# A change to a kernel

A Trainium2 kernel in Tile. Each change is traced through the code before it is run; then its result is given, and at the end why.

## The inputs

From the reference program:

~~~python
D_MODEL = 1024
BATCH = 1
SEQ = 512
DEPTH = 2
DEC_BATCH = 8
DEC_SEQ = 4
PAST_LEN = 4096
PAGE_SIZE = 128
N_MIXERS = 2
N_SSD_LAYERS = (DEPTH + 1) // 2
N_HGRN_LAYERS = DEPTH // 2
SSD_EXPAND = 2
SSD_D_INNER = SSD_EXPAND * D_MODEL
SSD_HEAD_DIM = 64
SSD_N_HEADS = SSD_D_INNER // SSD_HEAD_DIM
SSD_N_GROUPS = 4
SSD_HEADS_PER_GROUP = SSD_N_HEADS // SSD_N_GROUPS
SSD_D_STATE = 128
SSD_CONV_W = 4
SSD_GN = SSD_N_GROUPS * SSD_D_STATE
SSD_CONV_DIM = SSD_D_INNER + 2 * SSD_GN
SSD_IN_DIM = SSD_D_INNER + SSD_CONV_DIM + SSD_N_HEADS
SSD_CHUNK = 64
HGRN_EXPAND = 128
HGRN_N_HEADS = D_MODEL // HGRN_EXPAND
HGRN_DK = HGRN_EXPAND
HGRN_DV = D_MODEL // HGRN_N_HEADS
HGRN_F = HGRN_N_HEADS * HGRN_DK
HGRN_IN_DIM = 2 * HGRN_F + 2 * D_MODEL
HGRN_CHUNK = 32
LB_FLOOR = 1e-20
D_FF = 4 * D_MODEL
EPS = 1e-5
kernel_name = 'hybrid_ssd_hgrn2_decoder_step'
~~~

The reference program's inputs, by name, type and shape:

~~~text
x_prompt: float32 [1, 512, 1024]
x_sample: float32 [8, 4, 1024]
state_ssd_conv: float32 [1, 8, 3, 3072]
state_ssd_ssm: float32 [1, 8, 32, 64, 128]
state_hgrn: float32 [1, 8, 8, 128, 128]
norm_mix_w: float32 [2, 1024]
norm_mlp_w: float32 [2, 1024]
norm_f_w: float32 [1024]
ssd_w_in: float32 [1, 1024, 5152]
ssd_conv_w: float32 [1, 4, 3072]
ssd_conv_b: float32 [1, 3072]
ssd_dt_bias: float32 [1, 32]
ssd_a_log: float32 [1, 32]
ssd_d: float32 [1, 32]
ssd_norm_w: float32 [1, 2048]
ssd_w_out: float32 [1, 2048, 1024]
hgrn_w_in: float32 [1, 1024, 4096]
hgrn_lb_raw: float32 [1, 1024]
hgrn_norm_w: float32 [1, 1024]
hgrn_w_out: float32 [1, 1024, 1024]
mlp_w_up: float32 [2, 1024, 4096]
mlp_w_down: float32 [2, 4096, 1024]
~~~

## The kernel

This version passes the check below. Parts that the changes do not touch are left out, as marked.

~~~python
from contextlib import ExitStack
import numpy as np
import concourse.bass as bass
import concourse.tile as tile
from concourse import mybir
from concourse._compat import with_exitstack
F32 = mybir.dt.float32
F32R = mybir.dt.float32r
I32 = mybir.dt.int32
AF = mybir.ActivationFunctionType
ALU = mybir.AluOpType
ADD, SUB, MUL, MAX, MIN = ALU.add, ALU.subtract, ALU.mult, ALU.max, ALU.min
P = 128
D = 1024
KT = D // P
NP_ = 512
NS = 32
T = NP_ + NS
HF = T // 2
SEQS = 8
EPS = 1e-5
G = 4
def _order(text):
    seen, found = {}, []
    for x in text.split():
        n, x = (int(x[0]), x[1:]) if x[0].isdigit() else (1, x)
        for _ in range(n):
            j = seen.get(x, 0)
            seen[x] = j + 1
            found.append((x[0], int(x[1]), j))
# ... lines 31 to 37 stand in the diff
U_HGRN_IN = U_MLP + 64
U_HGRN_OUT = U_HGRN_IN + 32
U_MLP2 = U_HGRN_OUT + 8
N_UNITS = U_MLP2 + 64
SLOTS = (("p1", 0), ("p2", 1), ("n6", 3), ("q7", 4), ("n5", 6), ("p3", 9), ("q4", 12))
MLP_GROUPS = 4
def _mlp_plan(ub, last):
    plan = []
    pairs = []
# ... lines 47 to 50 left out
    for q in range(MLP_GROUPS):
# ... lines 52 to 55 left out
        else:
            pairs += [b + 2 * i for i in range(4)]
            new = slots()
            plan += new[:-2] + [part(downs[0], 0, 4), new[-2], part(downs[0], 4, 6), new[-1]]
            plan += [part(downs[1], 0, 6), part(downs[0], 6, 8), part(downs[1], 6, 8)]
        whole = last and q == MLP_GROUPS - 1
        pairs = [b + 8 + m for m in range(2, KT - 2 if whole else KT, 2)]
# ... lines 63 to 68 stand in the diff
V_D = 160
V_SSDN = 176
V_HGRNN = 192
V_LB = 200
N_VEC = 208
@with_exitstack
def trunk(ctx: ExitStack, tc: tile.TileContext, io):
    nc = tc.nc
    PS = bass.MemoryType.PSUM
    const = ctx.enter_context(tc.tile_pool(name="const", bufs=1))
    pers = ctx.enter_context(tc.tile_pool(name="pers", bufs=1))
    wraw = ctx.enter_context(tc.tile_pool(name="wraw", bufs=3))
    wcv = ctx.enter_context(tc.tile_pool(name="wcv", bufs=4))
    psb = ctx.enter_context(tc.tile_pool(name="psb", bufs=2, space=PS))
# ... lines 83 to 86 left out
    vec = const.tile([P, N_VEC], F32, name="vec")
# ... lines 88 to 93 left out
    first = [wraw.tile([P, 1024], F32, tag="raw", name=f"raw{i}") for i in range(2)]
# ... lines 95 to 101 left out
    nt = ctx.enter_context(tc.tile_pool(name="nt", bufs=2))
    cold = psm.tile([P, 512], F32, tag="mx", name="cold")
    for _ in range(3):
        nc.tensor.matmul(cold, ssq[:, :P], ssq[:, :512], start=True, stop=True)
    ready = {}
    loaded = {("u", i): t for i, t in enumerate(first)}
    state = {"load": 2, "conv": 0}
    loads = [("u", u) for u in range(U_MLP)]
    jobs = [(("u", u), u) for u in range(U_MLP)]
    def plan_mlp(ub, last):
        plan = _mlp_plan(ub, last)
        for x in plan:
            if x[0] in "ud":
                if x[0] == "u" or x[2] == 0:
                    loads.append(("u", x[1]))
                    jobs.append((("u", x[1]), len(loads) - 1))
            else:
                if x[0] == "p1":
                    loads.extend([("v", x[1]), ("u", x[1])])
                if x[0] == "q4":
                    loads.append(("a22", x[1]))
# ... lines 123 to 130 stand in the diff
    place = {key: i for i, (key, _) in enumerate(jobs)}
    mp = {}
    sp = {}
    def load_next():
        kind, u = loads[state["load"]]
        state["load"] += 1
# ... lines 137 to 151 stand in the diff
    def pinned(ins):
        tc.keep_in_program_order(ins)
    def split(raw, hi, lo, eng=None):
        nc.scalar.copy(hi, raw)
        (eng or nc.vector).tensor_tensor(lo, raw, hi.bitcast(F32), SUB)
    def conv_unit():
        if state["conv"] >= len(jobs):
            return
        (kind, u), at = jobs[state["conv"]]
# ... lines 161 to 167 stand in the diff
            if kind == "u":
                raw = loaded.pop(("u", u))
                hi = halves("whi", u)
                lo = lows.pop(u) if added(u) else halves("wlo", u)
                for a in range(2 if mp and u in by_load else 0):
                    nc.scalar.activation(lo[a], raw[:, 512 * a : 512 * a + 512], AF.Copy, scale=-1.0)
                    nc.gpsimd.dma_start(lo[a], io["W"][u][:, 512 * a : 512 * a + 512], accum_op=ADD)
                for a in range(2):
                    c = raw[:, 512 * a : 512 * a + 512]
                    if added(u) or mp and u in by_load:
                        nc.scalar.copy(hi[a], c)
                    else:
# ... lines 180 to 185 stand in the diff
    lows = {}
    def halves(tag, u):
        return [wcv.tile([P, 512], F32R, tag=tag, name=f"{tag}{u}_{a}") for a in range(2)]
    def added(u):
        return 3 < u < U_MLP and u % 3 == 0
    def added_low(u):
        raw = loaded["u", u]
        lo = sp["w"].tile([P, 1024], F32R, tag="wlo", bufs=1, name=f"wlo{u}")
        nc.scalar.activation(lo, raw, AF.Copy, scale=-1.0)
# ... lines 195 to 200 stand in the diff
        if name == "n6":
            s2 = mp["w"].tile([P, 512], F32, tag="s2", bufs=1, name=f"s2_{u}")
            nc.vector.tensor_tensor(s2, v[:, :512], a1[:, :512], ADD)
            loaded["s2", u] = s2
        if name == "q7":
            s2 = loaded["s2", u]
            nc.vector.tensor_tensor(s2, s2, a1[:, 512:], ADD)
        raw = {
            "p1": lambda: a1[:, :512], "p2": lambda: a1[:, 512:], "n6": lambda: s2, "q7": lambda: v[:, 512:],
            "n5": lambda: v[:, :512], "p3": lambda: loaded["s2", u], "q4": lambda: loaded["a22", u],
        }[name]()
        hi = wcv.tile([P, 512], F32R, tag="whi", name=f"fh{u}_{name}")
        lo = wcv.tile([P, 512], F32R, tag="wlo", name=f"fl{u}_{name}")
# ... lines 214 to 220 stand in the diff
            conv_unit()
    def take(key):
        i = place[key]
        if mp:
            ahead()
            assert state["conv"] > i
        else:
            while state["conv"] <= min(i + 1, len(jobs) - 1) and jobs[state["conv"]][0][0] == "u":
                conv_unit()
        return ready.pop(key)
    def unit(u):
        return take(("u", u))
    queues = [[], []]
    def tick():
        for q in queues:
            if q:
                q[0][1] -= 1
                while q and q[0][1] <= 0:
                    step(q)
    def step(q):
        try:
            q[0][1] += next(q[0][0])
        except StopIteration:
            left = q.pop(0)[1]
            if q:
                q[0][1] += left
    def background(gen, name, after=None, q=0, wait=1.0):
        i = len(queues[q])
        if after is not None:
            i = max([k + 1 for k, e in enumerate(queues[q]) if e[2] == after], default=0)
        queues[q].insert(i, [gen, wait if i == 0 else 0.0, name])
    def drain(name):
        for q in queues:
            while any(e[2] == name for e in q):
# ... lines 255 to 261 stand in the diff
        if run:
            order = [(k, j) for k0 in range(0, n, run) for js in ((0, 1), (2,)) for k in range(k0, min(k0 + run, n)) for j in js]
        for i, (k, j) in enumerate(order):
            oh, ol = ops[k]
            a, o = ((w[0], oh), (w[0], ol), (w[1], oh))[j]
            for h in range(2):
                nc.tensor.matmul(
# ... lines 269 to 275 stand in the diff
    def mx(name):
        return psm.tile([P, 512], F32, tag="mx", name=name)
    def v3(t):
        return t.rearrange("p (a b) -> p a b", a=2)
    def newton(ms, n, at=None):
        p = ms.shape[0]
        if at is None:
            r, t, m = (nt.tile([P, n], F32, tag=f"nw{c}", name=f"nw{c}")[:p] for c in "rtm")
        else:
            r, t, m = at
        nc.vector.tensor_scalar(r.bitcast(I32), ms.bitcast(I32), -0.5, 1597463007.0, MUL, ADD)
        nc.vector.tensor_scalar(m, ms, -0.5, None, MUL)
        for _ in range(3):
            nc.vector.tensor_tensor(t, r, r, MUL)
            nc.vector.tensor_tensor(t, t, m, MUL)
            nc.vector.scalar_tensor_tensor(r, t, 1.5, r, ADD, MUL)
        return r
# ... lines 293 to 308 left out
    def rstd_steps(scale, name, res, where, wait):
        n = T // 4
        pc = mx(f"{name}_pc")
        column_sums(pc, [ssq], n)
        rb = where.tile([P, T], F32, tag="rb", bufs=1, name=f"{name}_rb")
        r, t, m, ms = (rb[:, i * n : (i + 1) * n] for i in range(4))
        nc.vector.tensor_scalar(ms, pc[:, :n], scale, EPS, MUL, ADD)
        newton(ms, n, (r, t, m))
        yield wait
        pr = [mx(f"{name}_pr{a}") for a in range(2)]
        spread(pr, r, n)
        for a in range(2):
            nc.scalar.copy(rb[:, a * HF : (a + 1) * HF], pr[a][:, :HF])
        res.append(rb)
    def scaled_split(t, col, hi, lo):
        nc.scalar.activation(hi, t, AF.Copy, scale=col)
        nc.vector.scalar_tensor_tensor(lo, t, col, hi.bitcast(F32), MUL, SUB)
    def add_squares(t, first, name):
        if first:
            nc.scalar.activation(ssq[:, :T], t, AF.Square)
        else:
            sq = nt.tile([P, 571], F32, tag="t", name=name)[:, :T]
            nc.scalar.activation(sq, t, AF.Square)
            nc.vector.tensor_tensor(ssq[:, :T], ssq[:, :T], sq, ADD)
    uops = [None] * KT
    def new_uops(k, name):
        uops[k] = [pers.tile([P, T], F32R, tag=f"u{c}{k}", name=f"u{c}{k}_{name}") for c in "hl"]
# ... lines 336 to 342 left out
    def weighted(k):
        xw.append(pers.tile([P, T], F32, tag=f"uh{k}", name=f"xw{k}"))
# ... lines 345 to 348 left out
    def add_to_x(m, ps, then):
        with tc.high_priority():
            nc.vector.tensor_tensor(v3(x[m]), ps[:, :, :HF], v3(x[m]), ADD)
        if then is not None:
            then(m)
    def ssd(then):
        es = ExitStack()
        cp = es.enter_context(tc.tile_pool(name="s_const", bufs=1, reuse_waits="tile"))
        pool = es.enter_context(tc.tile_pool(name="s_pool", bufs=1, reuse_waits="tile"))
        p2 = es.enter_context(tc.tile_pool(name="s_p2", bufs=2, reuse_waits="tile"))
# ... lines 359 to 367 left out
        seqrow = cp.tile([P, SEQS], F32, name="seqrow")
        nc.sync.dma_start(seqrow, io["seqrow"])
        sel = cp.tile([P, NS], F32, name="sel")
# ... lines 371 to 377 left out
        vh = cp.tile([P, V_D - V_CONVB], F32, name="vh")
# ... lines 379 to 440 left out
        def z_product(u, ops=uops):
# ... lines 442 to 449 left out
        def first_gates():
# ... lines 451 to 460 left out
            background(rstd_steps(1.0 / D, "sn", res, nt, wait=2), "sn", wait=2)
            p2_ = z_product(2, xops)
            drain("sn")
# ... lines 464 to 468 left out
            drain("normed")
            background(dt_steps(pdx), "dt", wait=6)
# ... lines 471 to 688 left out
        def gated_norm(g, zs, ops):
# ... lines 690 to 699 left out
            yield from rstd_steps(1.0 / 2048, f"gn{g}", res, nt, wait=5)
# ... lines 701 to 820 left out
        def out_unit(u, g, j):
            if j == 0:
                drain(f"gate{g}")
# ... lines 824 to 830 left out
        ops = [[] for _ in range(G)]
        yr = [None] * G
        par = []
        for u, (kind, g, j) in enumerate(ORDER):
# ... lines 835 to 841 left out
    def mlp(name, plan, v0, then, last=False):
        es = ExitStack()
        pool = es.enter_context(tc.tile_pool(name=f"{name}_pool", bufs=4, reuse_waits="tile"))
        gp = es.enter_context(tc.tile_pool(name=f"{name}_g", bufs=8, reuse_waits="tile"))
        ws = es.enter_context(ExitStack())
        tp = ws.enter_context(tc.tile_pool(name=f"{name}_t", bufs=8, reuse_waits="tile"))
        mp["w"] = ws.enter_context(tc.tile_pool(name=f"{name}_w", bufs=2, reuse_waits="tile"))
        state["live"] = 2 * len(ready)
        res = []
        fops = {}
        gops = {}
        first = plan[0][1]
        sums = []
        def operands():
            yield from rstd_steps(1.0 / D, name, res, nt, wait=3)
            yield 3
            for k in range(4):
                n = []
                for j in (k, k + 4):
                    n.append(pool.tile([P, T], F32, tag="a", name=f"{name}_n{j}"))
                    nc.vector.scalar_tensor_tensor(n[-1], x[j], vec[:, v0 + j : v0 + j + 1], res[0], MUL, MUL)
                b11, b12, b21, b22 = n[0][:, :HF], n[0][:, HF:], n[1][:, :HF], n[1][:, HF:]
                bo = [gp.tile([P, HF], F32R, tag=f"b1{c}{k}", bufs=1, name=f"{name}_b1{c}{k}") for c in "hl"]
                split(b11, *bo)
                fops["p1", k] = bo
                yield 1.3
                bo = [gp.tile([P, T], F32R, tag=f"b2{c}{k}", bufs=1, name=f"{name}_b2{c}{k}") for c in "hl"]
                split(n[1], *bo)
                fops["p2", k] = [t[:, :HF] for t in bo]
                fops["p3", k] = [t[:, HF:] for t in bo]
                yield 1
                t12, t34 = (tp.tile([P, T], F32, tag=f"t{c}", name=f"{name}_t{c}{k}") for c in "hl")
                t1, t2, t3, t4 = t12[:, :HF], t12[:, HF:], t34[:, :HF], t34[:, HF:]
                nc.vector.tensor_tensor(t1, b11, b12, SUB)
                nc.vector.scalar_tensor_tensor(t2, t1, -1.0, b22, MUL, SUB)
                nc.vector.tensor_tensor(t3, b12, b22, SUB)
                nc.vector.tensor_tensor(t4, b21, t2, ADD)
                sums.append((k, t12, ("n5", "n6")))
                sums.append((k + 4, t34, ("q7", "q4")))
                yield 1.4
        def split_sums():
            for k, t, (n1, n2) in sorted(sums, key=lambda e: e[0]):
                bo = [pers.tile([P, T], F32R, tag=f"u{c}{k}", name=f"{name}_t{c}{k}") for c in "hl"]
                split(t, *bo)
                fops[n1, k % 4] = [t[:, :HF] for t in bo]
                fops[n2, k % 4] = [t[:, HF:] for t in bo]
                yield 0.5
            for i in (4, 6):
                square_forms(first + i, squares[i], squares[i + 1])
                yield 1
        background(operands(), name, wait=3)
# ... lines 893 to 911 left out
        banks = {}
# ... lines 913 to 925 left out
                th, tl = (tp.tile([P, T], F32R, tag=f"t{c}", name=f"{name}_g{c}{u}_{i}") for c in "hl")
# ... lines 927 to 931 left out
        def seventh(name_, u):
# ... lines 933 to 951 left out
            keep = {"p1": "s1", "n6": "sv", "n5": "sw"}.get(name_)
            if keep:
                with tc.high_priority():
                    d[keep] = pool.tile([P, HF], F32, tag=keep, bufs=1 + (keep == "sv"), name=f"{keep}_{u}")
                    nc.scalar.copy(d[keep], ps)
            if down:
                m = r - 8
                x1, x2 = ([x[i][:, :HF], x[i][:, HF:]] for i in (m, m + 1))
                at = {"p1": x1[0], "p2": x1[0], "p3": x1[1], "n6": x2[0], "q4": x2[0], "n5": x2[1], "q7": x2[1]}[name_]
                if keep:
                    nc.vector.tensor_tensor(at, at, d[keep], ADD if name_ == "p1" else SUB)
# ... lines 963 to 972 left out
                    nc.vector.tensor_tensor(d["p1"][:, :HF], ps, d["s1"], ADD)
                if name_ == "n5":
                    nc.vector.tensor_tensor(d["n6"][:, HF:], d["c"], d["sw"], SUB)
                if name_ == "q4":
                    nc.vector.tensor_tensor(d["n6"][:, :HF], ps, d["sv"], SUB)
# ... lines 978 to 982 left out
                g_tiles(u, d["p1"])
            if name_ == "q4":
                nc.scalar.activation(d["n6"], d["n6"], AF.Relu)
                g_tiles(u + 1, d["n6"])
                square_forms(u, d["p1"], d["n6"])
        g = {}
        acc = {}
        held = []
        for x_ in plan:
            if x_[0] == "u":
                if x_[1] == first + 7:
                    drain(name)
                    background(split_sums(), name, wait=1)
# ... lines 996 to 1004 left out
            elif x_[0] == "d":
                _, u, k0, k1, m, q = x_
                if k0 == 0:
                    acc[m] = [acc_tile(f"pd{q}_{m}"), None]
                    if last and q == MLP_GROUPS - 1 and m >= KT - 2:
                        if m == KT - 2:
                            continue
                        ops = [g[u - 8 - m + i] for i in range(8)]
# ... lines 1013 to 1022 left out
                if k1 == 8:
                    add_to_x(m, ps, then if q == MLP_GROUPS - 1 else None)
            else:
                if queues[0] and queues[0][0][2] == name:
                    drain(name)
                seventh(*x_)
        es.close()
        mp.clear()
# ... lines 1031 to 1049 stand in the diff
        mx_ = cp.tile([P, 8], F32, name="lb_max")
        nc.vector.tensor_tensor(mx_, raw, raw, MAX)
        p = cp.tile([P, 8], F32, name="lb_p")
        nc.vector.tensor_tensor(p, raw, mx_, SUB)
        nc.scalar.activation(p, p, AF.Exp)
        den = cp.tile([P, 8], F32, name="lb_den")
        nc.vector.reciprocal(den, p)
        nc.vector.tensor_tensor(p, p, den, MUL)
        lb = cp.tile([P, 8], F32, name="lb")
        nc.vector.tensor_tensor(lb, p, p, SUB)
        lbf = cp.tile([P, 8], F32, name="lbf")
        nc.vector.tensor_scalar(lbf, lb, 1e-20, None, MAX)
# ... lines 1062 to 1080 stand in the diff
            Tt = f
            s = 1
            lev = 0
            while s < P:
                pa = mx(f"pa{h}_{s}")
                if s < 32:
                    n = 2 if s == 1 else 1
                    pv4 = pa[:, : 4 * n * NS].rearrange("p (c n i) -> p c n i", n=n, i=NS)
                    for c in range(4):
                        for b in range(4):
                            bs = slice(c * P + b * NS, c * P + (b + 1) * NS)
                            nc.tensor.matmul(
                                pv4[b * NS : (b + 1) * NS, c], K[:, bs], QQ[:, 2 - n :, bs], start=True, stop=True,
                                tile_position=(0, b * NS),
                            )
                    if s <= 2:
                        o = 0 if s == 1 else 2
                        pss = pa[:NS, 256 : 256 + n * NS]
                        nc.tensor.matmul(pss, K[:, sc], QQ[:, 2 - n :, sc], start=True, stop=True)
                        nc.vector.tensor_tensor(
# ... lines 1101 to 1107 stand in the diff
                    for c in range(4):
                        for b in range(0, P, 2 * s):
                            o = c * P + b
                            nc.tensor.matmul(
                                pa[b : b + s, c * s : (c + 1) * s], K[:, o : o + s], Q[:, o + s : o + 2 * s],
                                start=True, stop=True, tile_position=(0, b),
                            )
                    for b in range(0, P, 2 * s):
                        nc.scalar.copy(att[b : b + s, :, b + s : b + 2 * s], pa[b : b + s, : 4 * s].rearrange("p (c i) -> p c i", i=s))
# ... lines 1117 to 1125 left out
                if s == 16:
                    nc.vector.tensor_tensor(
                        att.rearrange("p c (b i) -> p c b i", i=NS), ac.unsqueeze(2).to_broadcast([P, 4, 4, NS]),
                        bmask.unsqueeze(1).to_broadcast([P, 4, 4, NS]), MUL,
                    )
                if s == 2:
                    d["Ts"] = Tn[:, NP_ // 4 : T // 4]
                    nc.gpsimd.tensor_copy(
                        K[:, T:640].rearrange("p (a b) -> p a b", b=NS), K[:, sc].unsqueeze(1).to_broadcast([P, 3, NS])
                    )
                    nc.vector.tensor_tensor(sats[:, 0], sats[:, 0], sats[:, 1], ADD)
# ... lines 1137 to 1147 stand in the diff
            vz = d["vz"]
            pv = mx(f"pv{h}")
            for c in range(4):
                cs = slice(c * P, (c + 1) * P)
# ... lines 1152 to 1158 stand in the diff
            pvs = mx(f"pvs{h}")
            nc.tensor.transpose(pvs[:, :P], vr, ident)
# ... lines 1161 to 1169 stand in the diff
            d.update(vt=vt, vs=vs, vq=vq)
# ... lines 1171 to 1176 stand in the diff
            for c in range(4):
                cs = slice(c * P, (c + 1) * P)
# ... lines 1179 to 1191 stand in the diff
            S = pool.tile([P, 4, P], F32, tag="S", name=f"S{h}")
            nc.scalar.copy(S[:, 0], pS[:, :P])
# ... lines 1194 to 1200 stand in the diff
                nc.tensor.matmul(
# ... lines 1202 to 1213 stand in the diff
                nc.tensor.matmul(po[:, cs], att[:, c], vt[:, c], start=True, stop=(c == 0))
                if c > 0:
                    nc.tensor.matmul(po[:, cs], Q[:, cs], S[:, c - 1], start=False, stop=True)
# ... lines 1217 to 1244 stand in the diff
                nc.tensor.transpose(pt[:, c * P : (c + 1) * P], o2[:, c], ident)
            nc.tensor.transpose(pts[:, :NS], o2[:NS, 4], ident[:NS, :NS])
            g = d["g"]
# ... lines 1248 to 1300 stand in the diff
        ms2 = (KT - 2, KT - 1)
        for h in range(2):
            hs = slice(h * HF, (h + 1) * HF)
            sqs = []
            for m, (hi, lo), ps in zip(ms2, w, pss):
                for k, (oh, ol) in enumerate(ops):
                    for j, (a, o) in enumerate(((hi, oh), (hi, ol), (lo, oh))):
                        nc.tensor.matmul(
                            ps[:, h, :HF], block(a, k * P), o[:, hs], start=(k == 0 and j == 0), stop=(k == len(ops) - 1 and j == 2)
                        )
                sq = pool.tile([P, HF], F32, tag=f"sq{m}", name=f"sq{m}_{h}")
# ... lines 1312 to 1318 left out
            sq = sqs[1]
# ... lines 1320 to 1323 left out
            r, t, m_, ms = (rb[:, i * n : (i + 1) * n] for i in range(4))
# ... lines 1325 to 1354 left out
def _constants():
# ... lines 1356 to 1360 left out
    same = (j[:, None] // 4) == (j[None, :] // 4)
# ... lines 1362 to 1368 left out
    levels = []
# ... lines 1370 to 1395 left out
    for kind, g, j in ORDER:
# ... lines 1397 to 1412 left out
    hi = up(f["hgrn_w_in"][0])
# ... lines 1414 to 1443 left out
    io = {n: nc.dram_tensor(f"in_{n}", v.shape, mybir.dt.from_np(v.dtype), kind="ExternalInput").ap() for n, v in arrays.items()}
    for n, s in _OUT.items():
        io[n] = nc.dram_tensor(f"out_{n}", s, F32, kind="ExternalOutput").ap()
# ... lines 1447 to 1468 left out
~~~

## The check

Each version is built for the chip and then run in the instruction-level simulator with its race detector on. The run must end, and the outputs must be finite and agree with the reference within bounds. A version can fail by a data race, a semaphore race, a deadlock, NaN or inf, wrong values, a read of memory that it has not written, or a refusal by the build. The simulator fills memory that was never written with NaN and refuses most reads of bytes that still belong to an earlier tile. Tile gives a tile its slot at its first write; tiles of one tag take their slots in the order in which the code first writes them, while other ready work may be reordered; a deadlock over slots is found when the kernel is built.

## Change 1, to the kernel above

~~~diff
--- before.py
+++ after.py
@@ -31,7 +31,7 @@
     return found
 ORDER = _order("4z0 6i0 6i1 4z1 3i2 o0 i2 o0 i2 o0 i2 o0 2i3 o1 i3 o1 i3 o1 i3 o1 i3 4z2 4z3 4o2 4o3")
 PACE = (1.1, 0.9, 1.4, 0.8)
-PACE_LEVELS, PACE_STATES = 1.8, 1.6
+PACE_LEVELS, PACE_STATES = 2.6, 2.2
 U_SSD_IN = 0
 U_SSD_OUT = U_SSD_IN + 40
 U_MLP = U_SSD_OUT + 16
@@ -63,6 +63,14 @@
         if q == MLP_GROUPS - 1:
             plan += slots() + (downs[-2:] if whole else [])
     return plan
+def _hgrn_plan(ub):
+    pairs = [ub + i for i in range(4, 32, 2)]
+    forms = []
+    for i, u in enumerate(pairs):
+        for name, t in SLOTS:
+            t += 7 * i
+            forms.append((t, name, u))
+    return pairs, [x[1:] for x in sorted(forms, key=lambda x: x[0])]
 V_NMIX0, V_NMLP0, V_NMIX1, V_NMLP1, V_NF = 0, 8, 16, 24, 32
 V_CONVB = 40
 V_CONVW = 64
@@ -123,8 +131,21 @@
                 jobs.append((x, len(loads) - 1))
         return plan
     by_load = {ub + i for ub in (U_MLP, U_MLP2) for i in (1, 2, 3, 4, 5, 6, 8, 9)}
+    by_load |= {U_HGRN_IN + 2, U_HGRN_IN + 3} | set(range(U_HGRN_OUT, U_MLP2))
     plans = [plan_mlp(U_MLP, False)]
-    for u in range(U_HGRN_IN, U_MLP2):
+    hgrn_pairs, hgrn_forms = _hgrn_plan(U_HGRN_IN)
+    pair_at = {u: i for i, u in enumerate(hgrn_pairs)}
+    loads += [("u", U_HGRN_IN + i) for i in range(4)] + [("c", hgrn_pairs[0])]
+    loads += [(kind, hgrn_pairs[j]) for kind, j in (("v", 0), ("c", 1), ("a22", 0), ("va", 0))]
+    at = {x: len(loads) + i for i, x in enumerate(loads[-9:], -9)}
+    for u in range(U_HGRN_IN, U_HGRN_IN + 4):
+        jobs.append((("u", u), at["u", u]))
+    for i in range(1, len(hgrn_pairs)):
+        loads += [(kind, v) for kind, j in (("v", i), ("c", i + 1), ("a22", i), ("va", i)) for v in hgrn_pairs[j : j + 1]]
+        at |= {x: len(loads) + i for i, x in enumerate(loads[-4:], -4)}
+    for name, u in hgrn_forms:
+        jobs.append(((name, u), at[{"p1": "c", "p2": "c", "q4": "a22"}.get(name, "va"), u]))
+    for u in range(U_HGRN_OUT, U_MLP2):
         loads.append(("u", u))
         jobs.append((("u", u), len(loads) - 1))
     plans.append(plan_mlp(U_MLP2, True))
@@ -137,15 +158,23 @@
         if kind == "u":
             raw = wraw.tile([P, 1024], F32, tag="raw", name=f"raw{u}")
             nc.sync.dma_start(raw, io["W"][u])
+        elif kind == "c":
+            raw = wraw.tile([P, 1024], F32, tag="raw", name=f"raw{u}").bitcast(F32R)
+            nc.gpsimd.dma_start(raw, io["W"][u])
         elif kind == "a22":
-            raw = mp["w"].tile([P, 512], F32, tag="a22", bufs=1, name=f"a22_{u}")
+            raw = mp["w"].tile([P, 512], F32, tag="a22", bufs=2 if u in pair_at else 1, name=f"a22_{u}")
             nc.sync.dma_start(raw, io["W"][u + 1][:, 512:])
+        elif kind == "va":
+            raw = None
+            for c in (0, 512):
+                nc.gpsimd.dma_start(loaded["v", u][:, c : c + 512], io["W"][u + 1][:, :512], accum_op=ADD)
         else:
             raw = mp["w"].tile([P, 1024], F32, tag="v", bufs=2, name=f"v{u}")
             nc.sync.dma_start(raw[:, :512], io["W"][u + 1][:, 512:])
             nc.sync.dma_start(raw[:, 512:], io["W"][u][:, :512])
-            for c in (0, 512):
-                nc.gpsimd.dma_start(raw[:, c : c + 512], io["W"][u + 1][:, :512], accum_op=ADD)
+            if u not in pair_at:
+                for c in (0, 512):
+                    nc.gpsimd.dma_start(raw[:, c : c + 512], io["W"][u + 1][:, :512], accum_op=ADD)
         loaded[kind, u] = raw
     load_next()
     nc.scalar.dma_start(ident, io["ident"])
@@ -161,7 +190,8 @@
         state["conv"] += 1
         with tc.high_priority() if u > 2 else ExitStack():
             while state["load"] <= min(at + (3 if mp else 2 if "w" in sp else 1), len(loads) - 1):
-                if loads[state["load"]][0] != "u" and not mp:
+                kind_, u_ = loads[state["load"]]
+                if kind_ not in "uc" and (not mp or (u_ in pair_at) != ("h" in mp)):
                     break
                 load_next()
         with tc.high_priority() if u > 2 and not mp else ExitStack():
@@ -180,6 +210,10 @@
                         split(c, hi[a], lo[a])
                 if added(u + 1):
                     added_low(u + 1)
+                if u == U_HGRN_IN + 3:
+                    low_ahead(hgrn_pairs[0])
+            elif u in pair_at:
+                hi, lo = pair_form(kind, u)
             else:
                 hi, lo = form(kind, u)
         ready[kind, u] = (hi, lo)
@@ -195,6 +229,28 @@
         lows[u] = [lo[:, :512], lo[:, 512:]]
         for a in range(2):
             nc.gpsimd.dma_start(lows[u][a], io["W"][u][:, 512 * a : 512 * a + 512], accum_op=ADD)
+    def low_ahead(u):
+        hi = loaded["c", u]
+        lo = mp["w"].tile([P, 1024], F32R, tag="lo12", bufs=2, name=f"lo{u}")
+        nc.scalar.activation(lo, hi.bitcast(F32), AF.Copy, scale=-1.0)
+        nc.gpsimd.dma_start(lo, io["W"][u], accum_op=ADD)
+        lows[u] = lo
+    def pair_form(name, u):
+        if name in ("p1", "p2"):
+            return None, None
+        v = loaded["v", u]
+        if name == "n6":
+            s2 = mp["w"].tile([P, 512], F32, tag="s2", bufs=1, name=f"s2_{u}")
+            nc.vector.tensor_tensor(s2, v[:, 512:], loaded["a22", u], ADD)
+            loaded["s2", u] = s2
+        raw = {"n6": ("s2", 0), "q7": ("v", 512), "n5": ("v", 0), "p3": ("s2", 0), "q4": ("a22", 0)}[name]
+        raw = loaded[raw[0], u][:, raw[1] : raw[1] + 512]
+        hi = wcv.tile([P, 512], F32R, tag="whi", name=f"fh{u}_{name}")
+        lo = wcv.tile([P, 512], F32R, tag="wlo", name=f"fl{u}_{name}")
+        split(raw, hi, lo)
+        if name == "q7":
+            nc.gpsimd.dma_start(loaded["s2", u], io["W"][u][:, 512:], accum_op=ADD)
+        return [hi], [lo]
     def form(name, u):
         a1 = loaded["u", u]
         v = loaded.get(("v", u))
@@ -214,7 +270,8 @@
         split(raw, hi, lo)
         return [hi], [lo]
     def halves_of(job):
-        return 2 if job[0][0] == "u" else 1
+        (kind, u), _ = job
+        return 2 if kind == "u" else 0 if u in pair_at and kind in ("p1", "p2") else 1
     def ahead():
         while state["conv"] < len(jobs) and state["live"] + halves_of(jobs[state["conv"]]) <= 4:
             state["live"] += halves_of(jobs[state["conv"]])
@@ -255,7 +312,7 @@
                 step(q)
     def block(w, c):
         return w[c // 512][:, c % 512 : c % 512 + P]
-    def products(ps, w, ops, first, last, c0=0, step=P, run=0):
+    def products(ps, w, ops, first, last, c0=0, step=P, run=0, every=6):
         n = len(ops)
         order = [(k, j) for k in range(n) for j in range(3)]
         run = run or (4 if "w" in sp else 0)
@@ -269,7 +326,7 @@
                     ps[:, h, :HF], block(a, c0 + k * step), o[:, h * HF : (h + 1) * HF],
                     start=(first and i == 0), stop=(last and i == len(order) - 1),
                 )
-            if i % 6 == 5:
+            if i % every == every - 1:
                 tick()
     def acc_tile(name):
         return psb.tile([P, 2, 512], F32, tag="acc", name=name)
@@ -1031,19 +1088,22 @@
     def hgrn(then):
         es = ExitStack()
         cp = es.enter_context(tc.tile_pool(name="h_const", bufs=1, reuse_waits="tile"))
-        pool = es.enter_context(tc.tile_pool(name="h_pool", bufs=2, reuse_waits="tile"))
+        pool = es.enter_context(tc.tile_pool(name="h_pool", bufs=1, reuse_waits="tile"))
+        mp["w"] = pool
+        mp["h"] = True
+        state["live"] = 2 * len(ready)
         lmask = cp.tile([P, 5, NS], F32, name="lmask")
         nc.sync.dma_start(lmask, io["lmask"])
         bmask = cp.tile([P, 4, NS], F32, name="bmask")
         nc.sync.dma_start(bmask, io["bmask"])
-        idm = cp.tile([P, NS], F32, name="idm")
-        nc.sync.dma_start(idm, io["sel"])
         slmask = cp.tile([NS, 3, NS], F32, name="slmask")
         nc.sync.dma_start(slmask, io["slmask"])
         seqcol = cp.tile([P, SEQS, NS], F32, name="h_seqcol")
         nc.sync.dma_start(seqcol, io["seqcol"])
         seqrow = cp.tile([P, SEQS], F32, name="h_seqrow")
         nc.sync.dma_start(seqrow, io["seqrow"])
+        half = cp.tile([P, 5], F32, name="h_half")
+        nc.gpsimd.memset(half, -0.5)
         sel = cp.tile([P, NS], F32, name="h_sel")
         nc.sync.dma_start(sel, io["sel"])
         raw = vec[:, V_LB : V_LB + 8]
@@ -1062,19 +1122,160 @@
         olb = cp.tile([P, 8], F32, name="olb")
         nc.vector.tensor_scalar(olb, lb, -1.0, 1.0, MUL, ADD)
         res = []
-        background(rstd_steps(1.0 / D, "hn", res, nt, wait=3), "hn", wait=3)
+        u0 = U_HGRN_IN
+        v0 = V_NMIX1
+        fops = {}
+        sums = []
+        heads = [{} for _ in range(8)]
+        ops = [None] * 8
+        free = {"b1": False, "b2": False}
+        late = []
+        def operands():
+            yield from rstd_steps(1.0 / D, "hn", res, nt, wait=3)
+            yield 3
+            b1 = [[pool.tile([P, T], F32R, tag=f"b1{c}{i}", name=f"hn_b1{c}{i}") for c in "hl"] for i in range(2)]
+            for k in range(4):
+                n = []
+                for j in (k, k + 4):
+                    if j < 4:
+                        n.append(nt.tile([P, 571], F32, tag="t", name=f"hn_n{j}")[:, :T])
+                    else:
+                        n.append(pool.tile([P, T], F32, tag="ev", bufs=2, name=f"hn_n{j}"))
+                    nc.vector.scalar_tensor_tensor(n[-1], x[j], vec[:, v0 + j : v0 + j + 1], res[0], MUL, MUL)
+                b11, b12, b21, b22 = n[0][:, :HF], n[0][:, HF:], n[1][:, :HF], n[1][:, HF:]
+                bo = [t[:, k % 2 * HF : k % 2 * HF + HF] for t in b1[k // 2]]
+                split(b11, *bo)
+                fops["p1", k] = bo
+                yield 1.3
+                bo = [pool.tile([P, T], F32R, tag=f"b2{c}{k}", name=f"hn_b2{c}{k}") for c in "hl"]
+                split(n[1], *bo)
+                fops["p2", k] = [t[:, :HF] for t in bo]
+                fops["p3", k] = [t[:, HF:] for t in bo]
+                yield 1
+                t12, t34 = (pool.tile([P, T], F32, tag=f"o{c}{k}", name=f"hn_t{c}{k}") for c in "hl")
+                t1, t2, t3, t4 = t12[:, :HF], t12[:, HF:], t34[:, :HF], t34[:, HF:]
+                nc.vector.tensor_tensor(t1, b11, b12, SUB)
+                nc.vector.scalar_tensor_tensor(t2, t1, -1.0, b22, MUL, SUB)
+                nc.vector.tensor_tensor(t3, b12, b22, SUB)
+                nc.vector.tensor_tensor(t4, b21, t2, ADD)
+                sums.append((k, t12, ("n5", "n6")))
+                sums.append((k + 4, t34, ("q7", "q4")))
+                yield 1.4
+        def split_sums():
+            for k, t, (n1, n2) in sorted(sums, key=lambda e: e[0]):
+                bo = [pers.tile([P, T], F32R, tag=f"u{c}{k}", name=f"hn_t{c}{k}") for c in "hl"]
+                split(t, *bo)
+                fops[n1, k % 4] = [t[:, :HF] for t in bo]
+                fops[n2, k % 4] = [t[:, HF:] for t in bo]
+                yield 0.5
         def product(u):
             w = unit(u)
             ps = acc_tile(f"ps{u}")
-            products(ps, w, uops, True, True)
+            products(ps, w, uops, True, True, run=8 if u in by_load else 0, every=3)
+            state["live"] -= 2
             return ps
-        def project(u, name, ps=None):
-            ps = product(u) if ps is None else ps
-            t = pool.tile([P, T], F32, tag="ev", bufs=3, name=f"{name}{u}")
+        def target(u):
+            h, j = divmod(u - u0, 4)
+            d = heads[h]
+            if j == 0 and "QQ" not in d:
+                d["QQ"] = pool.tile([P, 2, T], F32, tag="q", bufs=2, name=f"q{h}")
+                d["q"] = d["QQ"][:, 0]
+            if j == 1 and "f" not in d:
+                d["f"] = pool.tile([P, T], F32, tag="f", name=f"f{h}")
+            if j == 2 and "v" not in d:
+                d["v"] = pool.tile([P, T], F32, tag="ev", bufs=2, name=f"vz{h}")
+            if j == 3 and "g" not in d:
+                d["g"] = pool.tile([P, T], F32, tag="g", bufs=3, name=f"g{h}")
+            return d["qfvg"[j]]
+        def gate(t, name):
+            sg = nt.tile([P, 571], F32, tag="t", name=name)[:, :T]
+            nc.scalar.activation(sg, t, AF.Sigmoid)
+            nc.vector.tensor_tensor(t, t, sg, MUL)
+        def complete(u):
+            h, j = divmod(u - u0, 4)
+            hc = slice(h, h + 1)
+            d = heads[h]
+            if j == 0:
+                gate(d["q"], f"sq{h}")
+            if j == 1:
+                f = d["f"]
+                K = d["K"] = pool.tile([P, 640], F32, tag="K", bufs=2, name=f"K{h}")
+                nf = K[:, :T]
+                nc.scalar.activation(nf, f, AF.Sigmoid, scale=-1.0)
+                nc.scalar.activation(f, f, AF.Sigmoid)
+                nc.vector.scalar_tensor_tensor(f, nf, lbf[:, hc], f, MUL, ADD)
+                nc.vector.tensor_tensor(d["QQ"][:, 1], d["q"], f, MUL)
+                nc.scalar.activation(nf, nf, AF.Copy, scale=olb[:, hc])
+                background(levels(h, d["QQ"], K, f, d), f"hl{h}", wait=4.5)
+            if j == 2:
+                d["vz"] = d["v"]
+            if j == 3:
+                gate(d["g"], f"sg{h}")
+        def project(u, ps):
+            t = target(u)
             nc.vector.tensor_tensor(v3(t), ps[:, :, :HF], v3(res[0]), MUL)
-            return t
+            complete(u)
+        banks = {}
+        def seventh(name, u):
+            if name == "p1":
+                t = acc_tile(f"hp{u}")
+                banks[u] = {"a": t[:, 0, :HF], "c": t[:, 1, :HF]}
+            d = banks[u]
+            if name == "p2":
+                d["b"] = mx(f"hb{u}")[:, :HF]
+            ps = d[{"p2": "b", "q7": "c", "q4": "c"}.get(name, "a")]
+            hi, lo = take((name, u))
+            if name in ("p1", "p2"):
+                c = slice(0, 512) if name == "p1" else slice(512, 1024)
+                hi, lo = [loaded["c", u][:, c]], [lows[u][:, c]]
+            n = 0
+            for k in range(4):
+                oh, ol = fops[name, k]
+                for j, (w, o) in enumerate(((hi, oh), (hi, ol), (lo, oh))):
+                    nc.tensor.matmul(
+                        ps, block(w, k * P), o, start=(name in ("p1", "p2", "q7") and n == 0),
+                        stop=(n == 11), skip_group_check=name in ("n6", "n5", "p3", "q4"),
+                    )
+                    n += 1
+                    if n == 6:
+                        tick()
+            if name not in ("p1", "p2"):
+                state["live"] -= 1
+            if name == "p1" and u != hgrn_pairs[-1]:
+                low_ahead(hgrn_pairs[pair_at[u] + 1])
+            keep = {"p1": "s1", "n6": "sv", "n5": "sw"}.get(name)
+            with tc.high_priority():
+                if keep:
+                    d[keep] = pool.tile([P, HF], F32, tag="sv" if keep == "sv" else "sw", bufs=1 + (keep == "sv"), name=f"{keep}_{u}")
+                    nc.scalar.copy(d[keep], ps)
+                if name == "p2":
+                    nc.vector.tensor_tensor(target(u)[:, :HF], ps, d["s1"], ADD)
+                if name == "n5":
+                    nc.vector.tensor_tensor(target(u + 1)[:, HF:], d["c"], d["sw"], SUB)
+                if name == "q4":
+                    nc.vector.tensor_tensor(target(u + 1)[:, :HF], ps, d["sv"], SUB)
+                if name == "p3":
+                    nc.scalar.copy(target(u)[:, HF:], ps)
+            if name == "p3":
+                complete(u)
+            if name == "q4":
+                complete(u + 1)
+            if u == hgrn_pairs[-1] and name in ("p1", "p3"):
+                free["b1" if name == "p1" else "b2"] = True
+                for h in [h for h in late if h in ((4, 5) if name == "p1" else (6, 7))]:
+                    late.remove(h)
+                    split_o(h)
+            tick()
+        def split_o(h):
+            if h >= 4 and not free["b1" if h < 6 else "b2"]:
+                late.append(h)
+                return
+            tag = f"o%s{h}" if h < 4 else f"b1%s{h - 4}" if h < 6 else f"b2%s{h - 6}"
+            ops[h] = [pool.tile([P, T], F32R, tag=tag % c, name=f"o{c}{h}") for c in "hl"]
+            split(heads[h]["g"], *ops[h])
         def levels(h, QQ, K, f, d):
             q, Q = QQ[:, 0], QQ[:, 1]
+            pace = PACE_LEVELS if h < 7 else 1.8
             ac = pool.tile([P, 4, NS], F32, tag="ac", name=f"ac{h}")
             att = pool.tile([P, 4, P], F32, tag="att", name=f"att{h}")
             sats = pool.tile([NS, 3, NS], F32, tag="sats", name=f"sats{h}")
@@ -1101,7 +1302,7 @@
                             sats[:, o : o + n], pss.rearrange("p (a b) -> p a b", b=NS), slmask[:, o : o + n], MUL
                         )
                     if s == 1:
-                        nc.vector.tensor_tensor(ac, pv4[:, :, 0], idm.unsqueeze(1).to_broadcast([P, 4, NS]), MUL)
+                        nc.vector.tensor_tensor(ac, pv4[:, :, 0], sel.unsqueeze(1).to_broadcast([P, 4, NS]), MUL)
                     nc.vector.copy_predicated(ac, lmask[:, lev : lev + 1].bitcast(I32).to_broadcast([P, 4, NS]), pv4[:, :, n - 1])
                     lev += 1
                 else:
@@ -1137,11 +1338,11 @@
                     nc.vector.tensor_tensor(sats[:, 0], sats[:, 0], sats[:, 2], ADD)
                 Tt = Tn
                 s *= 2
-                yield PACE_LEVELS
+                yield pace
                 if s == 16 and h < 7 or s == 8 and h == 7:
                     assert "vz" in d
                     values(h, d)
-                    yield PACE_LEVELS
+                    yield pace
             d.update(Tt=Tt, att=att, sats=sats, QQ=QQ, K=K)
             background(states(h, d), f"hs{h}", q=1)
         def values(h, d):
@@ -1152,7 +1353,7 @@
                 nc.tensor.transpose(pv[:, cs], vz[:, cs], ident)
             vt = pool.tile([P, 4, P], F32, tag="vt", name=f"vt{h}")
             nc.scalar.copy(vt.rearrange("p a b -> p (a b)"), pv)
-            vr = pool.tile([P, P], F32, tag="vr", name=f"vr{h}")
+            vr = pool.tile([P, P], F32, tag="o2", name=f"vr{h}")
             nc.gpsimd.tensor_copy(
                 vr.rearrange("p (a b) -> p a b", b=NS), vz[:, NP_:T].unsqueeze(1).to_broadcast([P, 4, NS])
             )
@@ -1161,9 +1362,7 @@
             vs = pool.tile([P, P], F32, tag="vs", name=f"vs{h}")
             nc.scalar.copy(vs, pvs[:, :P])
             vq = pool.tile([P, P], F32, tag="vq", name=f"vq{h}")
-            vh_ = pool.tile([P, P], F32R, tag="vh", name=f"vh{h}")
-            nc.scalar.copy(vh_, vs)
-            nc.scalar.copy(vq, vh_.bitcast(F32))
+            nc.scalar.copy(vq.bitcast(F32R), vs)
             for r in (32, 96):
                 rs = slice(r, r + 32)
                 nc.vector.tensor_tensor(vq[rs], vs[rs], vq[rs], SUB)
@@ -1171,6 +1370,7 @@
         def states(h, d):
             vt, vs, vq, Tt, Ts, att, sats, K = (d[i] for i in ("vt", "vs", "vq", "Tt", "Ts", "att", "sats", "K"))
             Q = d["QQ"][:, 1]
+            pace = PACE_STATES if h < 7 else 1.6
             st = pool.tile([P, SEQS, P], F32, tag="hst", name=f"hst{h}")
             nc.sync.dma_start(st, io["hgrn_in"][h])
             pk = mx(f"pk{h}")
@@ -1179,13 +1379,18 @@
                 nc.tensor.transpose(pk[:, cs], K[:, cs], ident)
             kt = pool.tile([P, 4, P], F32, tag="kt", name=f"kt{h}")
             nc.scalar.copy(kt.rearrange("p a b -> p (a b)"), pk)
-            qm = pool.tile([P, SEQS, NS], F32, tag="qm", name=f"qm{h}")
+            o2 = pool.tile([P, 5, P], F32, tag="o2", name=f"o2{h}")
+            qm = o2[:, :2].rearrange("p a (b c) -> p (a b) c", c=NS)
             nc.vector.tensor_tensor(qm, Q[:, sc].unsqueeze(1).to_broadcast([P, SEQS, NS]), seqcol, MUL)
-            vm = pool.tile([P, SEQS, P], F32R, tag="vm", bufs=1, name=f"vm{h}")
-            nc.vector.tensor_tensor(
-                vm, vq.unsqueeze(1).to_broadcast([P, SEQS, P]), seqrow.unsqueeze(2).to_broadcast([P, SEQS, P]), MUL
-            )
-            yield PACE_STATES
+            def values_of(i):
+                vm = pool.tile([P, 4, P], F32R, tag="vm", name=f"vm{h}_{i}")
+                nc.vector.tensor_tensor(
+                    vm, vq.unsqueeze(1).to_broadcast([P, 4, P]),
+                    seqrow[:, 4 * i : 4 * i + 4].unsqueeze(2).to_broadcast([P, 4, P]), MUL,
+                )
+                return vm
+            vm = values_of(0)
+            yield pace
             pS = mx(f"pS{h}")
             for c in range(4):
                 nc.tensor.matmul(pS[:, c * P : (c + 1) * P], kt[:, c], vt[:, c], start=True, stop=True)
@@ -1194,7 +1399,7 @@
             for c in range(1, 4):
                 nc.vector.scalar_tensor_tensor(S[:, c], S[:, c - 1], Tt[:, c : c + 1], pS[:, c * P : (c + 1) * P], MUL, ADD)
             nc.sync.dma_start(io["hgrn_p"][h], S[:, 3])
-            yield 0.5 * PACE_STATES
+            yield 0.5 * pace
             pz = mx(f"pz{h}")
             for s in range(SEQS):
                 c = s % 4
@@ -1202,12 +1407,12 @@
                     pz[32 * c : 32 * c + 32, :P], qm[:, s], st[:, s], start=(s < 4), stop=(s >= 4), tile_position=(0, 32 * c)
                 )
             nc.tensor.transpose(pz[:, P : 2 * P], K[:, NP_:], ident)
-            zi = pool.tile([P, P], F32, tag="zi", name=f"zi{h}")
+            zi = o2[:, 4]
             nc.scalar.copy(zi, pz[:, :P])
             kq = pool.tile([P, P], F32R, tag="kq", name=f"kq{h}")
             nc.scalar.copy(kq, pz[:, P : 2 * P])
             nc.vector.tensor_tensor(kq[64:], pz[64:, P : 2 * P], kq[64:].bitcast(F32), SUB)
-            yield 0.5 * PACE_STATES
+            yield 0.5 * pace
             po = mx(f"po{h}")
             for c in range(4):
                 cs = slice(c * P, (c + 1) * P)
@@ -1217,28 +1422,30 @@
             pzs = mx(f"pzs{h}")
             nc.tensor.matmul(pzs[:NS, :P], sel, zi, start=True, stop=False)
             nc.tensor.matmul(pzs[:NS, :P], sats[:, 0], vs[:NS], start=False, stop=True)
-            o2 = pool.tile([P, 5, P], F32, tag="o2", name=f"o2{h}")
-            nc.gpsimd.memset(o2[:, 4], 0.0)
-            nc.scalar.activation(o2[:, :4].rearrange("p a b -> p (a b)"), po, AF.Square)
-            nc.scalar.activation(o2[:NS, 4], pzs[:NS, :P], AF.Square)
-            ms = pool.tile([P, 5], F32, tag="oms", name=f"oms{h}")
-            nc.vector.tensor_reduce(ms, o2, mybir.AxisListType.X, ADD)
-            nc.vector.tensor_scalar(ms, ms, 1.0 / P, EPS, MUL, ADD)
-            r = newton(ms, 5)
-            nc.vector.tensor_tensor(
-                o2[:, :4], po.rearrange("p (a b) -> p a b", b=P), r[:, :4].unsqueeze(2).to_broadcast([P, 4, P]), MUL
-            )
-            nc.vector.tensor_scalar(o2[:NS, 4], pzs[:NS, :P], r[:NS, 4:5], None, MUL)
-            yield PACE_STATES
+            ms = pool.tile([P, 5], F32, tag="oms", bufs=2, name=f"oms{h}")
+            nc.gpsimd.memset(ms, 1.0)
+            for c in range(4):
+                nc.scalar.activation(o2[:, c], po[:, c * P : (c + 1) * P], AF.Square, accum_out=ms[:, c : c + 1])
+            nc.scalar.activation(o2[:NS, 4], pzs[:NS, :P], AF.Square, accum_out=ms[:NS, 4:5])
+            nc.gpsimd.tensor_scalar(ms, ms, 1.0 / P, EPS, MUL, ADD)
+            r = pool.tile([P, 5], F32, tag="or", bufs=2, name=f"or{h}")
+            nc.gpsimd.tensor_tensor(r, ms, half, ALU.pow)
+            yield pace
             for i in range(2):
                 pn = mx(f"pn{h}_{i}")
-                nc.tensor.matmul(pn, kq, vm[:, 4 * i : 4 * i + 4].rearrange("p s v -> p (s v)"), start=True, stop=True)
+                nc.tensor.matmul(pn, kq, vm.rearrange("p s v -> p (s v)"), start=True, stop=True)
                 for j in range(4):
                     s = 4 * i + j
                     nc.vector.scalar_tensor_tensor(st[:, s], st[:, s], Ts[:, s : s + 1], pn[:, j * P : (j + 1) * P], MUL, ADD)
-                yield PACE_STATES
+                if i == 0:
+                    nc.vector.tensor_tensor(
+                        o2[:, :4], po.rearrange("p (a b) -> p a b", b=P), r[:, :4].unsqueeze(2).to_broadcast([P, 4, P]), MUL
+                    )
+                    nc.vector.tensor_scalar(o2[:NS, 4], pzs[:NS, :P], r[:NS, 4:5], None, MUL)
+                    vm = values_of(1)
+                yield pace
             nc.sync.dma_start(io["hgrn_s"][h], st)
-            yield PACE_STATES
+            yield pace
             pt = mx(f"pt{h}")
             pts = mx(f"pts{h}")
             for c in range(4):
@@ -1248,53 +1455,37 @@
             wcol = vec[:, V_HGRNN + h : V_HGRNN + h + 1]
             nc.vector.scalar_tensor_tensor(g[:, :NP_], pt, wcol, g[:, :NP_], MUL, MUL)
             nc.vector.scalar_tensor_tensor(g[:, NP_:], pts[:, :NS], wcol, g[:, NP_:], MUL, MUL)
-            split(g, *ops[h])
-            yield PACE_STATES
-        def head(u, h):
-            hc = slice(h, h + 1)
-            pq, pf = None, None
-            if h == 0:
-                pq, pf = product(u), product(u + 1)
-                drain("hn")
-            qz = project(u, "qz", pq)
-            QQ = pool.tile([P, 2, T], F32, tag="q", name=f"q{h}")
-            q, Q = QQ[:, 0], QQ[:, 1]
-            nc.scalar.activation(q, qz, AF.Sigmoid)
-            nc.vector.tensor_tensor(q, qz, q, MUL)
-            fz = project(u + 1, "fz", pf)
-            f = pool.tile([P, T], F32, tag="f", name=f"f{h}")
-            K = pool.tile([P, 640], F32, tag="K", name=f"K{h}")
-            nf = pool.tile([P, T], F32, tag="nf", name=f"nf{h}")
-            nc.scalar.activation(f, fz, AF.Sigmoid)
-            nc.scalar.activation(nf, fz, AF.Sigmoid, scale=-1.0)
-            nc.vector.scalar_tensor_tensor(f, nf, lbf[:, hc], f, MUL, ADD)
-            nc.vector.tensor_scalar(K[:, :T], nf, olb[:, hc], None, MUL)
-            nc.vector.tensor_tensor(Q, q, f, MUL)
-            d = {}
-            background(levels(h, QQ, K, f, d), f"hl{h}", wait=2.5)
-            d["vz"] = project(u + 2, "vz")
-            gz = project(u + 3, "gz")
-            g = pool.tile([P, T], F32, tag="g", name=f"g{h}")
-            nc.scalar.activation(g, gz, AF.Sigmoid)
-            nc.vector.tensor_tensor(g, gz, g, MUL)
-            d["g"] = g
+            split_o(h)
+            yield pace
         sc = slice(NP_, T)
-        u = U_HGRN_IN
-        ops = [[pool.tile([P, T], F32R, tag=f"o{c}{h}", bufs=1, name=f"o{c}{h}") for c in "hl"] for h in range(8)]
-        for h in range(8):
-            head(u, h)
-            u += 4
-        for half in range(2):
-            if half:
+        background(operands(), "hn", wait=3)
+        first = [product(u0 + i) for i in range(2)]
+        while not res:
+            step(queues[0])
+        for i in range(2):
+            project(u0 + i, first[i])
+        for i in range(2, 4):
+            project(u0 + i, product(u0 + i))
+        drain("hn")
+        background(split_sums(), "hs", q=1)
+        for name, u in hgrn_forms:
+            if name == "n6" and u == hgrn_pairs[0]:
+                drain("hs")
+            seventh(name, u)
+        u = U_HGRN_OUT
+        for half_ in range(2):
+            if half_:
                 drain("hs7")
-            for mp in range(4):
+            for m in range(4):
                 w = unit(u)
                 u += 1
                 for i in range(2):
-                    ps = acc_tile(f"pho{half}_{mp}_{i}")
-                    products(ps, w, ops[4 * half : 4 * half + 4], True, True, i * P, 2 * P)
-                    add_to_x(2 * mp + i, ps, then if half == 1 else None)
+                    ps = acc_tile(f"pho{half_}_{m}_{i}")
+                    products(ps, w, ops[4 * half_ : 4 * half_ + 4], True, True, i * P, 2 * P, every=3)
+                    add_to_x(2 * m + i, ps, then if half_ == 1 else None)
+                state["live"] -= 2
         es.close()
+        mp.clear()
     def finish(w, ops, pss):
         es = ExitStack()
         pool = es.enter_context(tc.tile_pool(name="f_pool", bufs=2, reuse_waits="tile"))
~~~

### Trace

**1. Hunks in order.**
- PACE constants: background pacing only.
- `_hgrn_plan`: 14 pairs `ub+4..ub+30`, 7 forms each.
- - `by_load`, `loads`, `jobs`: new kinds `c`, `va`.
- `load_next`: `c` is a gpsimd DMA into tag `raw` (bufs 3) as F32R. `a22` gets bufs 2 and `va` accumulates into `v`.
- `conv_unit`: a load gate by `"h" in mp`, plus calls to `low_ahead` and `pair_form`.
- `low_ahead`: tag `lo12`, bufs 2. `pair_form`: `s2` bufs 1, `whi`, `wlo`, accumulate into `s2`.
- `halves_of`, `products(every)`: tick counts.
- `hgrn` head: `h_pool` bufs 1, `mp["w"]`, `half`; `idm` goes.
- `operands`, `split_sums`, `target`, `complete`, `seventh`, `split_o`: tags `b1*`, `b2*`, `o*`, `uh/ul`, `ev`, `q`, `f`, `K`, `g`, `acc`, `mx`.
- `levels`, `values`: `sel`, `vr` on tag `o2`, `vq` written as F32R.
- `states`: `qm` and `zi` inside `o2`, `vm` halved, `accum_out`, gpsimd `pow`.
- Main loop over `hgrn_forms`.

**2. Form order.** SLOTS gives t = 0,1,3,4,6,9,12 plus 7i.
- Pair 0: p1 0, p2 1, n6 3, q7 4, n5 6, p3 9, q4 12.
- Pair 1: 7, 8, 10, 11, 13, 16, 19.
- Merged: p1₀ p2₀ n6₀ q7₀ n5₀ p1₁ p2₁ p3₀ n6₁ q7₁ q4₀ n5₁ p1₂.

At most two `acc` tiles are live, since `hp` of pair i ends at 7i+12 and pair i+2 starts at 7i+14. That fits `psb` bufs=2.

**3. The seven products.** Let A11, A12 be `W[u]` halves and A21, A22 be `W[u+1]` halves. After `va`, `v[:, :512]` = A22+A21 and `v[:, 512:]` = A11+A21.
- `pair_form` n6 takes `s2 = v[:,512:] + a22` = A11+A21+A22. The old `form` has `v[:,:512] + a1[:,:512]`, the same sum.
- p3 adds A12 by DMA; the old code adds `a1[:, 512:]`.
- The accumulate comes after n6's `split` in program order and before p3's, and Tile tracks it on the tile.
- With `s2` bufs=1, p3₀ (t=9) is converted before n6₁ (t=10), so the slot order holds.

C12 check: bank a ends at A11·b11 + s2·t2 + (A21+A22)·t1 + (s2+A12)·b22, with t1 = b11−b12 and t2 = −t1−b22.
- A11 terms: b11 − t1 − b22 + b22 = b12.
- A12 terms: b22.
- A21 and A22 terms: t2 + t1 + b22 = 0.

The result is A11 b12 + A12 b22, which is correct.

**4. PSUM bits.** Banks a and c are `t[:,0]` and `t[:,1]`, 2 KiB each. `start` is set at p1, p2 and q7 only. The Trainium skill, PSUM — Partial Sum Buffer, says the first-matmul flag clears bits only in its own bank, so q7's start leaves a alone. n6, n5 and p3 add onto a, and q4 adds onto c. The copies `s1`, `sv`, `sw` read the same tile between groups and are tracked.
- Tag `sw` (bufs 1) runs s1₀ (0, read at 1), sw₀ (6, read at once), s1₁ (7), with no overlap.
- `sv` (bufs 2): sv₀ lives 3 to 12, sv₁ 10 to 19, and sv₂ starts at 17, after 12.

**5. Load positions.** The first block adds 4+1+4 = 9 entries, matching `loads[-9:]`. For i=13, `hgrn_pairs[14:15]` is empty, so 3 entries are added and `loads[-4:]` merely re-records `va` of pair 12 at its true index.
- Are `v` and `a22` loaded before use? n6 has `at["va"]`, which follows `a22`.
- Is `loaded["c", next]` there for `low_ahead`? Pair 0's p1 job sits at index 4 and loads through 7, covering c₁ at 6. For pair i≥1, c_i is in block i−1 and +3 reaches `v_i`; `c_{i+1}` is at +4. p2 has zero halves and `ahead()` runs on to n6_i-type jobs, but in sorted order p1_i is followed by p2_i, p3_{i−1} and n6_i. The job n5_{i−1} precedes p1_i with `at` = va_{i−1} = c_i+2, which loads through c_i+5. So c_{i+1} is loaded.

**6. Tag `raw`, bufs 3.** Loads run to `at+3`. Converting unit 1 asks for c₀ while units 1 to 3 hold slots, so c₀ waits for unit 1's split, which is traced in that same conversion. c₁ waits for unit 3 or earlier, and c₂ takes a third slot. c₃ is traced on converting a job with `at`=va₁ (n6₁), which loads va₁+3 = v₂, c₃, a22₂, and needs c₀ free; c₀'s last read is p2₀ at t=1. These waiting DMAs sit on the gpsimd queue.
- `v₂` (bufs 2) needs v₀ released. v₀'s last reader is n5₀'s split, converted before n6₁.
- `a22₂` needs a22₀, read by q4₀'s split, which is converted after n6₁ and q7₁. The sync DMA waits for that split. The split needs a `whi` slot freed by matmuls whose weights are already loaded.
- `va₂` is loaded only later.

No cycle appears in the printed lines.

**7. Reuse of `uh/ul` and `o*`.** `split_sums` rewrites the `uh/ul` tags after products u0..u0+3 have read `uops`. It reads the `t12/t34` tiles in `o{c}{k}`, and `drain("hs")` finishes it before n6₀. `split_o(0)` comes later.
- Heads 4 to 7 reuse `b1*0,1` and `b2*0,1` only once `free` is set after the last p1 or p3.
- `ops[0..3]` exist long before the output loop.
- `drain("hs7")` matches only if `levels(7)` has already queued `hs7`. The first half gives 8 products of 4 ticks, 32 in all. `levels(7)` started at t=96 (q4 of pair 12), with 4.5 + 8×1.8 ≈ 19 ticks, so it ends in time.

**8. Bufs 1 under paced overlap.** A head spans 14 forms × 2 ticks = 28. `levels` takes 4.5 + 8×2.6 ≈ 25 and `states` about 7×2.2 ≈ 15, so `levels(h+1)` starts about 7 ticks after `states(h)` does.
- `att` of h+1 is first written at s=16, after `po` has read the old one.
- `sats` of h+1 is written at s=1, about 7 ticks into `states(h)`. Its reader `pzs` comes at 1+2.2+1.1+1.1 = 5.4. The margin is about 2 ticks.
- `f` of h+1 is first written at n5 (t−13 from its completion). Old `f` is read at levels s=1, and lines 1117 to 1125 that allocate `Tn` are left out.
- `vr` on tag `o2` comes at s=16 of h+1, about 17 ticks after `states(h)` begins, against `o2`'s last read near 12.
- `assert "vz"`: v completes 4 t-units (about 8 ticks) after f, and s=16 comes at 4.5+3×2.6+2.6 ≈ 15.

`po` and `pzs` now stay live across a yield on tag `mx`. The bufs of `psm` is in left-out lines.

**9. `o2` overlays.** `qm` (256 floats, `o2[:, :2]`) is read by the `pz` matmuls before Square overwrites it. `zi = o2[:,4]` is read by `pzs` before `o2[:NS,4]` is rewritten. Of `o2[:,4]` the later transposes read only `o2[:NS,4]`. `ms[32:,4]` is set by `memset(ms, 1.0)`, so `pow` stays finite.

Does `accum_out` add onto that 1.0? The Trainium skill, ScalarE activation tables, says sums go into the engine's accumulator and are then written out, so the memset value is replaced. Whether the accumulator resets per instruction, the Trainium skill does not say.

**10. New operands.** The gpsimd `memset`, `tensor_scalar` and `pow` touch SBUF only. The F32→F32R DMA is a cast and sits on gpsimd, as the Trainium skill, DMA: Bandwidth & Descriptors, requires. `idm` and `sel` both load `io["sel"]`. `nf` aliases `K[:, :T]` and is scaled after `f` has read it. The SBUF total cannot be formed from the printed lines.

**11. Forecast.** The algebra, PSUM flags and tag orders close, and no fault is certain. The riskiest new access is `s2` being accumulated by DMA between two splits. It is closed by being issued after n6's `split` and before p3's on a tracked tile. Slot deadlock under bufs 1 (step 8, `mx`) and SBUF space remain open, in that order. A pass is forecast.

Verdict before the run: it passes the check (chance of passing: 60 in 100).

### Result

The version deadlocked.

~~~text
DeadlockException: Deadlock detected!
Tile vr7_14818 (needed by I-14819, InstTensorCopy from kernel.py::1357) is waiting for a slot of tag 'o2' of pool 'h_pool' (bufs=1); all of that tag's slots are held by o26_14551.
Tile raw161_15302 (needed by I-15303, InstDMACopy from kernel.py::160) is waiting for a slot of tag 'raw' of pool 'wraw' (bufs=3); all of that tag's slots are held by raw158_15068, raw159_15162, raw160_15226.
Tile pho1_1_0_15314 (needed by I-15315, InstMatmult from kernel.py::325) is waiting for a slot of tag 'acc' of pool 'psb' (bufs=2); all of that tag's slots are held by pho1_0_0_15238, pho1_0_1_15269.
Tile wlo158_1_15307 (needed by I-15310, InstActivation from kernel.py::203) is waiting for a slot of tag 'wlo' of pool 'wcv' (bufs=4); all of that tag's slots are held by wlo156_1_15167, wlo157_0_15230, wlo157_1_15231, wlo158_0_15306.
Tile whi158_1_15305 (needed by I-15313, InstTensorCopy from kernel.py::208) is waiting for a slot of tag 'whi' of pool 'wcv' (bufs=4); all of that tag's slots are held by whi156_1_15165, whi157_0_15228, whi157_1_15229, whi158_0_15304.
If the tiles on a line above must be live at the same time, raise bufs= for their tag or give some of them another tag.
  line 1644, in kernel: nc = _build(arrays)
  line 1638, in _build: with tile.TileContext(nc) as tc:
~~~

## Trying a fix

`vr7` waits for the one `o2` slot, held by `o26`; the `raw`, `acc`, `wlo` and `whi` waits are backlog behind head 7. Count ticks from head 6's gate. `states(6)` starts near 26 and traces its last `o2` reads, the `pt` and `pts` transposes, at 40. Head 7's gate is at 28; with pace 1.8 and `s == 8`, `values(7)` comes at 28 + 4.5 + 3 × 1.8 = 37.9. So `pvs7` precedes `pt` on tag `mx`: `vr7` needs `o26` released, while its later transposes need their slots after `pvs7`. Moving `vr` to tag `o2` set this off; step 8 counted only `s == 16`. `vr` needs a 512-byte slot freed earlier. Tag `vs` gives it: `vs7` follows in the same call and needs `vs6` released anyway, while a separate tag would add SBUF.

~~~diff
--- before.py
+++ after.py
@@ -1354,5 +1354,5 @@
             vt = pool.tile([P, 4, P], F32, tag="vt", name=f"vt{h}")
             nc.scalar.copy(vt.rearrange("p a b -> p (a b)"), pv)
-            vr = pool.tile([P, P], F32, tag="o2", name=f"vr{h}")
+            vr = pool.tile([P, P], F32, tag="vs", name=f"vr{h}")
             nc.gpsimd.tensor_copy(
                 vr.rearrange("p (a b) -> p a b", b=NS), vz[:, NP_:T].unsqueeze(1).to_broadcast([P, 4, NS])
~~~

`vs6` is last read by `pzs6` near tick 31, seven ticks before `vr7`; `vs7` then waits only for the `pvs7` transpose, its own source. No bytes are added, and the next `o2` write is in `states(7)` near 47, after 40. `sats`, `vt` and `vq` of head 7 also follow head 6's reads. Open risks are the unprinted `psm` count, faults in the second MLP hidden so far, and values from `pow` or `accum_out`. Chance of passing: 77 in 100.

The patched version passed the check.

The run confirms that `vr` on `o2` held up the build, and that the other four waits went with it. No run tested a hunk alone, and the patched version was not run on a chip. The tick counts assume that the left-out lines hold no yield, which the try does not say. The patch cures the fault for the check. The copy into `vr` now waits for the release of the previous head's `vs` instead of its `o2`. A tag of its own for `vr` would avoid that wait for 512 bytes per partition.

## Why change 1 failed

The deciding rule is Tile's, as the check states it: tiles of one tag are first written in code order. It binds `mx` as well as `o2`, which likely closes the cycle; the message shows only the wait for the slot. Before the change the early `values` call could not wait on `o2`, because `vr` had its own tag, in a pool with `bufs=2`.

On a chip. The build stops while the instructions are being ordered, so no program exists and nothing reaches a chip.

The trace in hindsight. Step 8 visited the place and closed it wrongly: "`vr` on tag `o2` comes at s=16 of h+1, about 17 ticks after `states(h)` begins, against `o2`'s last read near 12." It assumed that the last head is paced like the others.

Two printed lines say otherwise: `pace = PACE_LEVELS if h < 7 else 1.8` and `s == 8 and h == 7`. Step 7 even used the 1.8. For head 7, `vr` comes 12 ticks after `states(6)` begins.

"Near 12" was also short. The yields before `pt` add up to 6×2.2 = 13.2, so tick 14, and 12 falls before 14.

In the same step, "t−13" for `f` is wrong: n5 at 6 and q4 at 12 are 6 units, or 12 ticks, apart. Step 1 lists `halves_of` under tick counts, but it feeds `state["live"]`, which limits how far `ahead` converts. Step 11's claim that the "tag orders close" fell with it, and the slot deadlock under bufs 1 that it left open is what happened, on `o2`. The SBUF space it left open and the `s2` accumulation it called riskiest stand in the patched version too and do not fail the check there.

To carry over. When a change puts two tiles from different paced background generators on one `bufs=1` tag, count for every trip, including a last trip with its own pace or trigger, whether the second tile's first write is traced after the first tile's last read.
